# A change to a kernel

A Trainium2 kernel in Tile for eight cores. Each change is traced through the code before it is run; then its result is given, and at the end why.

## The inputs

From the reference program:

~~~python
D_MODEL = 2048
BATCH = 1
SEQ = 256
DEPTH = 2
N_MIXERS = 2
GRID_W = 64
NORM_EPS = 1e-6
MLSTM_HEADS = 4
MLSTM_V_DIM = D_MODEL // MLSTM_HEADS
MLSTM_QK_DIM = MLSTM_V_DIM // 2
MLSTM_CHUNK = 128
MLSTM_F_BIAS_LO = 3.0
MLSTM_F_BIAS_HI = 6.0
MLSTM_IN = 2 * MLSTM_HEADS * MLSTM_QK_DIM + 2 * MLSTM_HEADS * MLSTM_V_DIM + 4 * MLSTM_HEADS
ATTN_HEAD_DIM = 128
ATTN_Q_HEADS = D_MODEL // ATTN_HEAD_DIM
ATTN_KV_HEADS = 4
ATTN_GROUPS = ATTN_Q_HEADS // ATTN_KV_HEADS
ATTN_Q_BLOCK = 128
ROPE_THETA = 10000.0
ATTN_IN = (ATTN_Q_HEADS + 2 * ATTN_KV_HEADS) * ATTN_HEAD_DIM
PEER_HEADS = 8
PEER_N_KEYS = 128
PEER_EXPERTS = PEER_N_KEYS ** 2
PEER_TOPK = 16
PEER_QUERY_DIM = 256
PEER_HALF = PEER_QUERY_DIM // 2
PEER_TOKEN_BLOCK = 128
PEER_V_SCALE = PEER_HEADS ** -0.5
kernel_name = "hybrid_mlstm_axialgqa_peer_encoder"
_drawn_inputs = setup_float32
def setup_float32(seed: int = 0) -> dict:
    key = jax.random.key(0)
    ks = jax.random.split(key, 17)
    n_a = (DEPTH + N_MIXERS - 1) // N_MIXERS
    n_b = DEPTH // N_MIXERS
    f32 = jnp.float32
    nrm = lambda k, shape, scale: jax.random.normal(k, shape, f32) * scale
    gain = lambda k, shape: 1.0 + 0.05 * jax.random.normal(k, shape, f32)
    nq = ATTN_Q_HEADS * ATTN_HEAD_DIM
    f_bias = jnp.linspace(MLSTM_F_BIAS_LO, MLSTM_F_BIAS_HI, MLSTM_HEADS, dtype=f32)
    base = jnp.array([0.0, 1.0, 0.0, 1.0], f32)[:, None] * f_bias[None, :]
    return {
        'x': nrm(ks[0], (BATCH, SEQ, D_MODEL), 1.0),
        'ln_mix': gain(ks[1], (DEPTH, D_MODEL)),
        'ln_ffn': gain(ks[2], (DEPTH, D_MODEL)),
        'mlstm_w_in': nrm(ks[3], (n_a, D_MODEL, MLSTM_IN), D_MODEL ** -0.5),
        'mlstm_gate_bias': base[None] + nrm(ks[4], (n_a, 4, MLSTM_HEADS), 0.1),
        'mlstm_head_norm': gain(ks[5], (n_a, MLSTM_HEADS, MLSTM_V_DIM)),
        'mlstm_w_out': nrm(ks[6], (n_a, MLSTM_HEADS * MLSTM_V_DIM, D_MODEL), (MLSTM_HEADS * MLSTM_V_DIM) ** -0.5),
        'attn_w_in': nrm(ks[7], (n_b, D_MODEL, ATTN_IN), D_MODEL ** -0.5),
        'attn_q_norm': gain(ks[8], (n_b, ATTN_HEAD_DIM)),
        'attn_k_norm': gain(ks[9], (n_b, ATTN_HEAD_DIM)),
        'attn_w_out': nrm(ks[10], (n_b, nq, D_MODEL), nq ** -0.5),
        'peer_wq': nrm(ks[11], (DEPTH, D_MODEL, PEER_HEADS * PEER_QUERY_DIM), D_MODEL ** -0.5),
        'peer_k1': nrm(ks[12], (DEPTH, PEER_N_KEYS, PEER_HALF), PEER_HALF ** -0.5),
        'peer_k2': nrm(ks[13], (DEPTH, PEER_N_KEYS, PEER_HALF), PEER_HALF ** -0.5),
        'peer_u': nrm(ks[14], (DEPTH, PEER_EXPERTS, D_MODEL), D_MODEL ** -0.5),
        'peer_v': nrm(ks[15], (DEPTH, PEER_EXPERTS, D_MODEL), PEER_V_SCALE),
    }
def setup_float32(seed=0):
    import zlib
    import numpy as np
    out = dict(_drawn_inputs(seed))
    spreads = {}
    factors = {'attn_q_norm': 4.857, 'attn_k_norm': 4.643}
    for name, (base, spread) in spreads.items():
        noise = np.random.default_rng([zlib.crc32(name.encode()), seed]).standard_normal(out[name].shape)
        drawn = base * np.exp(spread * noise) if base else spread * noise
        out[name] = __import__('jax').numpy.asarray(drawn.astype(out[name].dtype))
    for name, factor in factors.items():
        out[name] = (out[name] * factor).astype(out[name].dtype)
    return out
def setup_inputs():
    return {k: jnp.asarray(v).astype(jnp.bfloat16) for k, v in setup_float32(0).items()}
~~~

## The kernel

This version passes the check below. Parts that the changes do not touch are left out, as marked.

~~~python
import numpy as np
import concourse.bass as bass
import concourse.tile as tile
from concourse import mybir
from concourse.masks import make_identity
AF = mybir.ActivationFunctionType
ALU = mybir.AluOpType
AX = mybir.AxisListType
BF = mybir.dt.bfloat16
F32 = mybir.dt.float32
F16 = mybir.dt.float16
I32 = mybir.dt.int32
ALLG = [list(range(8))]
EPS = 1e-6
ENG = {mybir.EngineType.PE, mybir.EngineType.Activation, mybir.EngineType.DVE, mybir.EngineType.Pool, mybir.EngineType.SP}
SH8 = ("core_a", "core_b", "hbm")
GROUPS = [(0, 1, 16, 0), (1, 1, 8, 16), (2, 1, 5, 24), (3, 1, 4, 29), (4, 1, 3, 33), (5, 3, 2, 36), (8, 8, 1, 42)]
NC = 50
NSLOT = 12
def input_shard_spec():
    return {
        "mlstm_head_norm": (None, ("core_a", "core_b"), "hbm"),
        "peer_wq": (None, None, SH8),
        "peer_u": (None, SH8, None),
        "peer_v": (None, SH8, None),
    }
def kernel(tc, ins, outs):
    nc = tc.nc
    K(tc, nc, ins, outs[0]).run()
class Carve:
    def __init__(self, pool, tag, bufs, kb=4):
        self.pool, self.tag, self.bufs, self.size = pool, tag, bufs, kb * 1024
        self.left, self.cur = 0, None
    def tile(self, shape, dt, **kw):
        size = 2 if dt in (BF, F16) else 4
        n = 1
        for d in shape[1:]:
            n *= d
        nb = (n * size + 31) // 32 * 32
        if nb > self.left:
            self.cur = self.pool.tile([128, self.size // 2], BF, tag=self.tag, bufs=self.bufs, name="carve")
            self.left = self.size
        o = (self.size - self.left) // 2
        self.left -= nb
        v = self.cur[0:shape[0], o:o + n * size // 2]
        if dt != BF:
            v = v.bitcast(dt)
        if len(shape) > 2:
            names = ["a", "b", "c", "d"][:len(shape) - 1]
            v = v.rearrange("p (%s) -> p %s" % (" ".join(names), " ".join(names)),
                            **{m: d for m, d in zip(names[1:], shape[2:])})
        return v
class K:
    def __init__(self, tc, nc, ins, out):
        self.tc, self.nc, self.ins, self.out = tc, nc, ins, out
        self.fq = []
        self.ugate = self.uhold = None
    def run(self):
        tc = self.tc
        with (
            tc.sbuf_pool(name="cst", bufs=1) as self.cst,
            tc.sbuf_pool(name="wk", bufs=1) as self.wk,
            tc.sbuf_pool(name="slab", bufs=1) as self.slab,
            tc.psum_pool(name="ps", bufs=1) as self.pp,
            tc.manual_schedule(engines=ENG),
        ):
            self.body()
    def mm(self):
        return self.pp.tile([128, 512], F32, tag="mm", bufs=4, name="mm")
    def gp(self):
        return self.pp.tile([128, 512], F32, tag="g", bufs=2, name="gps")
    def trp(self, shape, dt=F32):
        return self.pp.tile(shape, dt, tag="tr", bufs=2, name="tr")
    def slot(self, shape, dt=BF, name="slot"):
        return self.slab.tile(shape, dt, tag="slot", bufs=NSLOT, name=name)
    def sm(self, n, name, bufs=2):
        return self.wk.tile([128, n], F32, tag=name, bufs=bufs, name=name)
    def bcast(self, dst, src, pattern):
        tc = self.tc
        with tc.collective(replica_groups=ALLG, shared_outs=[dst], sems=1) as cc:
            (recv,) = cc.sems
            kw = dict(repeat=pattern) if pattern[0] == "R" and "(S" not in pattern else dict(rearrange=pattern)
            inc = cc.remote_dma_broadcast_einops(dst, src, remote_sem=recv, **kw)
            cc.wait_inc(recv, inc, acquire=[dst])
    def ag(self, dst, src):
        self.bcast(dst.bitcast(I32), src.bitcast(I32), "R p f -> S p R f")
    def a2a(self, dst, src):
        self.bcast(dst, src, "R p (S f) -> S p R f")
    def rsqrt(self, out, ss, n, scale=None, mix=()):
        mix = list(mix)
        go = lambda: mix and mix.pop(0)()
        v = self.nc.vector
        cols = out.shape[-1]
        x = self.sm(4, "rq_x")[:, 0:cols]
        y = self.sm(4, "rq_y")[:, 0:cols]
        t = self.sm(4, "rq_t")[:, 0:cols]
        v.tensor_scalar(x, ss, -0.5 / n if scale is None else scale, -0.5 * EPS, op0=ALU.mult, op1=ALU.add)
        go()
        v.tensor_scalar(y.bitcast(I32), x.bitcast(I32), -0.5, 0x5F3759DF - 2 ** 22 - 2 ** 30, op0=ALU.mult, op1=ALU.add)
        go()
        for it in range(2):
            if cols == 1:
                v.scalar_tensor_tensor(t, in0=y, scalar=y, in1=x, op0=ALU.mult, op1=ALU.mult)
            else:
                v.tensor_tensor(t, y, y, op=ALU.mult)
                go()
                v.tensor_tensor(t, t, x, op=ALU.mult)
                go()
            v.scalar_tensor_tensor(out if it == 1 else y, in0=t, scalar=1.5, in1=y, op0=ALU.add, op1=ALU.mult)
    def split_hl(self, hi, lo, ps, g=None):
        nc = self.nc
        nc.scalar.activation(hi, ps, AF.Copy, scale=1.0 if g is None else g)
        nc.vector.scalar_tensor_tensor(lo, in0=ps, scalar=1.0 if g is None else g, in1=hi, op0=ALU.mult, op1=ALU.subtract)
    def busy(self, n):
        t = self.mm()
        for _ in range(n):
            self.nc.tensor.matmul(t[:], lhsT=self.idb[:], rhs=self.iorep[:, 0:32, :].rearrange("p a b -> p (a b)"), start=True, stop=True)
    def fill(self, n):
        for _ in range(n):
            if self.fq:
                self.fq.pop(0)()
    def consts(self):
        nc, cst, ins = self.nc, self.cst, self.ins
# ... lines 124 to 126 left out
        self.x = self.wk.tile([128, 2, 2048], BF, tag="ge", name="x")
# ... lines 128 to 130 left out
        gr = cst.tile([16, 128], BF, name="gr")
        nc.sync.dma_start(out=gr[0:16, :], in_=ins["ln_mix"][0].rearrange("(k p) -> k p", p=128))
        self.idb = cst.tile([128, 128], BF, name="idb")
        make_identity(nc, self.idb[:])
        self.idf = cst.tile([128, 128], F32, name="idf")
        make_identity(nc, self.idf[:])
        self.gr = gr
        self.gcol = cst.tile([128, 22], F32, name="gcol")
        self.warm = cst.tile([128, 1], F32, name="warm")
        self.eps = cst.tile([128, 1], F32, name="eps")
        nc.gpsimd.memset(self.eps[:], EPS)
        self.zrow = cst.tile([2, 256], F32, name="zrow")
        nc.gpsimd.memset(self.zrow[:], 0.0)
        self.nsel = cst.tile([2, 2, 128], F32, name="nsel")
        nc.gpsimd.memset(self.nsel[:], -1.0)
        nc.gpsimd.affine_select(self.nsel[:], self.nsel[:], pattern=[[1, 2], [0, 128]], base=0, channel_multiplier=-1,
                                compare_op=ALU.is_equal, fill=0.0)
        cv = self.cv_un = Carve(self.wk, "ev", 2, 5)
        self.trif = cv.tile([128, 256], F32, name="trif")
        nc.gpsimd.memset(self.trif[:], 1.0)
        nc.gpsimd.affine_select(self.trif[:], self.trif[:], pattern=[[1, 256]], base=0, channel_multiplier=-1,
                                compare_op=ALU.is_ge, fill=0.0)
        self.trib = cv.tile([128, 256], F32, name="trib")
        nc.gpsimd.memset(self.trib[:], 1.0)
        nc.gpsimd.affine_select(self.trib[:], self.trib[:], pattern=[[-1, 256]], base=128, channel_multiplier=1,
                                compare_op=ALU.is_ge, fill=0.0)
    def consts_pool(self):
        nc, cst = self.nc, self.cst
        self.iorep = cst.tile([128, 128, 16], BF, name="iorep")
        nc.gpsimd.iota(self.iorep[:], pattern=[[1, 128], [0, 16]], base=0, channel_multiplier=0,
                       allow_small_or_imprecise_dtypes=True)
        self.jrev = cst.tile([128, 128], I32, name="jrev")
        nc.gpsimd.iota(self.jrev[:], pattern=[[-1, 128]], base=127, channel_multiplier=0)
        self.crev = cst.tile([128, NC], I32, name="crev")
        nc.gpsimd.iota(self.crev[:], pattern=[[-1, NC]], base=63, channel_multiplier=0)
    def gain_loads(self):
        nc, ins = self.nc, self.ins
        self.gown = self.cst.tile([3, 256], BF, name="gown")
        for row, nm, L in ((0, "ln_ffn", 0), (1, "ln_mix", 1), (2, "ln_ffn", 1)):
            src = ins[nm][L].rearrange("(p r c) -> r p c", p=4, r=8)
            nc.sync.dma_start(out=self.gown[row:row + 1, :].rearrange("o (p c) -> o p c", p=4), in_=src[bass.ds(self.pid_s, 1)])
    def key_loads(self):
        self.kn = []
        for L in range(2):
            for h, nm in enumerate(("peer_k1", "peer_k2")):
                kn = self.wk.tile([128, 128], BF, name=f"kn{L}{h}")
                self.nc.sync.dma_start(out=kn[:], in_=self.ins[nm][L])
                self.kn.append(kn)
    def consts2(self):
# ... lines 180 to 184 left out
        self.aiota = cst.tile([128, 16, 32], BF, name="aiota")
# ... lines 186 to 188 left out
        for L in range(2):
            kt = cst.tile([128, 2, 128], BF, name=f"kT{L}")
# ... lines 191 to 195 left out
        self.idh = cst.tile([128, 128], F16, name="idh")
        nc.vector.tensor_copy(self.idh[:], self.idb[:])
    def load_wout(self, src, name, eng=None, pid=None, t=None, gate=None):
        if t is None:
            t = self.slot([128, 16, 256], name=name)
        v = src.rearrange("(k q) (p r c) -> q k p r c", q=128, p=4, r=8)
        for p in range(4):
            ld = (eng or self.nc.sync).dma_start(out=t[:, :, p * 64:(p + 1) * 64],
                                   in_=v[:, :, p, bass.ds(self.pid_s if pid is None else pid, 1), :].rearrange("q k o c -> q k (o c)"))
            if gate is not None and p == 0:
                self.after(ld, gate)
        return t
    def load_perm(self, t, src, eng=None, whole=False):
        v = src.rearrange("(p r d j) c -> p d r j c", p=4, r=8, j=2)
        for p in range(4):
            o = t[p * 32:(p + 1) * 32].rearrange("q (r j) c -> q r j c", j=2)
            if whole:
                (eng or self.nc.sync).dma_start(out=o, in_=v[p])
                continue
            for j in range(2):
                self.nc.sync.dma_start(out=o[:, :, j, :], in_=v[p][:, :, j, :])
    def load_wq(self, L, eng=None):
        t = self.slot([128, 16, 256], name="wq")
        self.load_perm(t, self.ins["peer_wq"][L], eng, whole=True)
        return t
    def u_load(self, L, i):
        un = self.slab.tile([128, 8, 512], BF, tag="un", bufs=2, name="un")
        gate, self.ugate = self.ugate, None
        v = self.ins["peer_u"][L, i * 256:(i + 1) * 256, :].rearrange("(g e) (p c) -> p e g c", e=32, p=4)
        for p in range(4):
            ld = self.nc.sync.dma_start(out=un[p * 32:(p + 1) * 32], in_=v[p])
            if gate is not None and p == 0:
                self.after(ld, gate)
        return un
    def u_start(self, L, n=8):
        self.ut = [None] * n
        uns = [None] * n
        def load(i):
            uns[i] = self.u_load(L, i)
        def piece(i, q):
            def f():
                if q == 0:
                    self.ut[i] = self.slot([128, 8, 256, 2], name="ut")
                for g in (2 * q, 2 * q + 1):
                    self.nc.vector.transpose(self.ut[i][:].rearrange("p r e j -> p r (e j)").bitcast(F32)[:, :, g * 32:g * 32 + 32],
                                             uns[i][:, g, :].bitcast(F32).rearrange("p (r d) -> p r d", r=8))
                if q == 3 and i + 2 < n:
                    if self.uhold is None:
                        load(i + 2)
                    else:
                        self.uhold.append(lambda: load(i + 2))
            return f
# ... lines 248 to 250 left out
    def u_lhs(self, ut, i, b):
        return ut[i // 2][:, b // 2, (i % 2) * 128:(i % 2) * 128 + 128, b % 2]
    def after(self, inst, dep):
        self.tc.add_manual_dep(
            inst.ins, dep.ins.name,
            mybir.DependencyInfo(mybir.DependencyClass.Sync, mybir.DependencyReason.DATA), reason="pacing")
    def load_v(self, L, i, gate=None):
        vt = self.slot([128, 2, 2048], name="vt")
        v = self.ins["peer_v"][L, i * 256:(i + 1) * 256, :].rearrange("(h p) d -> p h d", p=128)
        for h in range(2):
            ld = self.nc.sync.dma_start(out=vt[:, h, :], in_=v[:, h, :])
            if gate is not None:
                self.after(ld, gate)
        return vt
    def share(self, xc, grow, prev=None):
        nc, wk = self.nc, self.wk
        xs = xc
        n = 512 if prev is None else 256
        pay = wk.tile([128, 514], BF, tag="pay", bufs=2, name="pay")
        if prev is not None:
            xs = wk.tile([128, 256], F32, tag="xs", bufs=2, name="xs")
            nc.vector.tensor_scalar(xs[:], xc[:], prev, None, op0=ALU.mult)
        tp = [self.trp([128, 128]) for _ in range(2)]
        sq = wk.tile([128, 256], BF, tag="sq", bufs=2, name="sq")
        nc.scalar.activation(sq[:], xc[:], AF.Square, accum_out=pay[:, n:n + 2].bitcast(F32))
        xv = xs[:].rearrange("t (j c) -> t j c", j=2)
        for j in range(2):
            nc.tensor.transpose(tp[j][:], xv[:, j, :], self.idf[:])
        for j in range(2):
            g = self.gcol[:, grow + j:grow + j + 1]
            if prev is None:
                self.split_hl(pay[:, j * 128:(j + 1) * 128], pay[:, 256 + j * 128:256 + (j + 1) * 128], tp[j][:], g)
            elif j == 0:
                nc.vector.tensor_scalar(pay[:, 0:128].bitcast(F16), tp[0][:], g, None, op0=ALU.mult)
            else:
                nc.scalar.activation(pay[:, 128:256].bitcast(F16), tp[1][:], AF.Copy, scale=g)
        ev = wk.tile([128, 8, n + 2], BF, tag="ev", bufs=2, name="ev")
        self.ag(ev[:], pay[:, 0:n + 2])
        return ev
    def rms(self, ev, inv_prev=None):
        nc = self.nc
        n = ev.shape[-1] - 2
        ss = self.sm(1, "ss")
        self.gate = nc.vector.tensor_reduce(ss[:], ev[:, :, n:n + 2].bitcast(F32).rearrange("p r o -> p (r o)"), axis=AX.X, op=ALU.add)
        rstd = self.sm(1, "rstd", 4)
        self.rsqrt(rstd[:], ss[:], 2048.0)
        if inv_prev is None:
            return rstd, rstd
        rel = self.sm(1, "rel", 4)
        nc.vector.tensor_tensor(rel[:], inv_prev[:], rstd[:], op=ALU.mult)
        return rstd, rel
    def inverse(self, rstd):
        r = self.sm(1, "inv", 4)
        self.nc.vector.reciprocal(r[:], rstd[:])
        return r
    def peer(self, L, evs, wq, vt, early_loads, late_loads, hooks, after_tile, inv_prev=(None, None)):
        nc, wk = self.nc, self.wk
        hl = L == 0
        ut = self.ut
        xdt = BF if hl else F16
        xn = wk.tile([128, 16, 256], xdt, tag="xn", name="xn")
        nparts = 2 if hl else 1
        qTs, rels, rstds, scs = [], [], [], []
        cv = Carve(wk, "B", 3)
        part = lambda a, n, b: (evs[a][:, b // 2, n * 256 + (b % 2) * 128:n * 256 + (b % 2) * 128 + 128]
                                if hl else evs[a][:, b // 2, (b % 2) * 128:(b % 2) * 128 + 128].bitcast(F16))
        tk = [None, None]
        for a in range(2):
# ... lines 319 to 333 left out
            qT = [wk.tile([128, 256], xdt, tag=f"qT{n}", bufs=2, name="qT") for n in range(nparts)]
            if hl:
                self.split_hl(qT[0][:], qT[1][:], qp[:, 0:256])
            else:
                nc.scalar.copy(qT[0][:], qp[:, 0:256])
            sp = self.gp()
# ... lines 340 to 343 left out
            sc = cv.tile([128, 2, 128], F32)
            pc = cv.tile([128, 2, 128], F32)
# ... lines 346 to 348 left out
            rbb = wk.tile([128, 128], F32 if hl else F16, tag="rbb", bufs=2, name="rbb")
# ... lines 350 to 360 left out
        ge = wk.tile([128, 16, 256], BF, tag="ge", name="ge")
        gt = wk.tile([128, 16, 256], BF, tag="gt", name="gt")
        idT = wk.tile([128, 3, 256], BF, tag="idT", name="idT")
# ... lines 364 to 379 left out
        def step(g, n):
            for _ in range(n):
                if next(g, 1) == 1:
                    return
        def ids(a):
            tp = self.trp([128, 3, 128], BF)
            for c in range(3):
                nc.tensor.transpose(tp[:, c, :], ess[a][:, c].rearrange("p r k -> p (r k)"), self.idb[:])
            nc.vector.tensor_copy(idT[:, :, a * 128:(a + 1) * 128], tp[:])
        def prep(m):
            t0 = m * 16
            if m % 2 == 0:
                A = wk.tile([128, 16, 32], BF, tag="A", bufs=2, name="A")
                nc.vector.tensor_tensor(
                    A[:], self.aiota[:], idT[:, 0:1, t0:t0 + 32].broadcast_to([128, 16, 32]), op=ALU.is_equal)
                nc.gpsimd.tensor_tensor(A[:], A[:], idT[:, 2:3, t0:t0 + 32].broadcast_to([128, 16, 32]), op=ALU.mult)
                st["A", m // 2] = A
            B = st["B", m] = wk.tile([128, 128, 16], BF, tag="B", bufs=3, name="B")
            nc.vector.tensor_tensor(B[:], self.iorep[:], idT[:, 1:2, t0:t0 + 16].broadcast_to([128, 128, 16]), op=ALU.is_equal)
        def picks(m):
            t0 = m * 16
            if m % 2 == 0:
                st["g"] = self.gp()
            A, B, g = st["A", m // 2], st["B", m], st["g"]
            for t in range(16):
                o = (m % 2) * 16 + t
                nc.tensor.matmul(g[:, o * 16:o * 16 + 16], lhsT=B[:, :, t], rhs=A[:, :, o], start=True, stop=True)
            if m % 2 == 1:
                nc.scalar.copy(gt[:, :, t0 - 16:t0 + 16], g[:].rearrange("p (t i) -> p i t", i=16))
        def hmul(eng, ta, tb, i0, i1):
            eng.tensor_tensor(ge[:, i0:i1, ta:tb], gt[:, i0:i1, ta:tb], ge[:, i0:i1, ta:tb], op=ALU.mult)
        def spread(a):
            es = wk.tile([128, 3, 8, 16], BF, tag="es", bufs=2, name="es")
            nc.gpsimd.tensor_copy(es[:].rearrange("p c r k -> p r c k"), evi[a][:].rearrange("p r (c k) -> p r c k", k=16))
            ess.append(es)
        act = act_gen()
        for a in range(2):
            t16 = self.topk1(*tk[a])
            pk = self.topk2(t16)
            ev = evi[a] = wk.tile([128, 8, 48], BF, tag="evi", bufs=2, name="evi")
            self.ag(ev[:], pk[:])
            if a == 0:
                spread(0)
            self.fill(2)
            step(act, 64)
        step(act, 16)
        ids(0)
        prep(0)
        prep(1)
        self.fill(40)
        if hl:
            self.u_start(1)
        spread(1)
        step(act, 24)
        ids(1)
        for m in range(8):
            prep(m + 2)
            if m % 2 == 1 or m > 3:
                self.fill(1)
            picks(m)
            if m < 7:
                step(act, 9)
            if m == 5:
                hmul(nc.gpsimd, 0, 64, 0, 12)
        hmul(nc.vector, 64, 128, 0, 12)
        step(act, 256)
        hmul(nc.vector, 0, 128, 12, 16)
        hooks.get("after_act", lambda: None)()
        xo = []
        rcs = [None, None]
        def vgen(a, chunks, first):
            ops = [self.mm() for _ in range(4)]
            rcs[a] = []
            where = {n: (c, c.index(n)) for c in chunks for n in c}
            po = None
            for i, n in [(i, n) for i in range(first) for n in range(4)] + [(i, n) for n in range(4) for i in range(first, 16)]:
                nc.tensor.matmul(ops[n][:], lhsT=ge[:, i, a * 128:(a + 1) * 128],
                                 rhs=vt[i // 2][:, i % 2, n * 512:(n + 1) * 512], start=(i == 0), stop=(i == 15))
                if i == 15:
                    c, k = where[n]
                    kw = lambda t: dict(tag="B", bufs=3) if len(c) > 1 else dict(tag=t, bufs=2)
                    if k == 0:
                        po = wk.tile([128, 8, len(c), 64], BF, name="po", **kw("pT"))
                    e = nc.vector.tensor_copy if len(chunks) == 1 and n % 2 == 0 else nc.scalar.copy
                    cp = e(po[:, :, k, :], ops[n][:].rearrange("t (r c) -> t r c", r=8))
                    if a == 1:
                        self.ugate = cp
                    if k == len(c) - 1:
                        rc = wk.tile([128, 8, len(c) * 64], BF, name="rc", **kw("p"))
                        self.a2a(rc[:], po[:].rearrange("t r p c -> t (r p c)"))
                        rcs[a].append((rc, c[0], len(c)))
                yield
        def total(a):
            sp = self.gp()
            for k, (rc, p0, np_) in enumerate(rcs[a]):
                for r in range(8):
                    mm = nc.tensor.matmul(sp[:, p0 * 64:(p0 + np_) * 64], lhsT=self.idb[:], rhs=rc[:, r, :],
                                          start=(r == 0 and k == 0), stop=(r == 7), skip_group_check=True)
                    if r == 0 and k == 0:
                        self.gate = mm
            x = wk.tile([128, 256], F32, tag="xo", bufs=4, name="xo")
            nc.vector.tensor_tensor(x[:].rearrange("t (j p d) -> t p j d", j=2, p=4),
                                    sp[:, 0:256].rearrange("t (p d j) -> t p j d", p=4, j=2),
                                    self.xres[a][:].rearrange("t (j p d) -> t p j d", j=2, p=4), op=ALU.add)
            return x
        def vlast():
            todo = []
            for a in range(2):
                for n in range(4):
                    o = self.mm()
                    for i in range(16):
# ... lines 491 to 494 left out
                        if i == 15:
                            po = wk.tile([128, 512], BF, tag="pT", bufs=2, name="po")
                            nc.scalar.copy(po[:], o[:])
                            rc = wk.tile([128, 8, 64], BF, tag="p", bufs=2, name="rc")
# ... lines 499 to 501 left out
            todo.pop(0)()
        v0 = vgen(0, ((0, 1, 2, 3),), 16) if hl else vlast()
        for m in range(8, 16):
            if m + 2 < 16:
                prep(m + 2)
            self.fill(1)
            picks(m)
            step(v0, 7)
            if m == 11:
                hmul(nc.gpsimd, 128, 192, 0, 16)
        hmul(nc.vector, 192, 256, 0, 16)
        if not hl:
            step(v0, 1000)
            return
        hooks.get("after_h", lambda: None)()
        hooks.get("after_g", lambda: None)()
        self.fill(2)
        step(v0, 64)
        self.fill(3)
        v1 = vgen(1, ((0, 1, 2), (3,)), 8)
        step(v1, 14)
        xo.append(total(0))
        hooks.get("after_rc", lambda: None)()
        step(v1, 6)
        st0 = after_tile(0, xo[0])
        self.fill(4)
        self.uhold = []
        self.fill(1)
        hooks.get("in_v1", lambda x: None)(st0)
        step(v1, 64)
        for f in self.uhold:
            f()
        self.uhold = None
        w = hooks.get("wait1", lambda x: iter(()))(st0)
        next(w, 1)
        xo.append(total(1))
        st1 = after_tile(1, xo[1])
# ... lines 539 to 541 left out
    def topk1(self, sc, pc):
        nc = self.nc
        nc.vector.scalar_tensor_tensor(pc.bitcast(I32), in0=sc.bitcast(I32), scalar=-128,
                                       in1=self.jrev[:].unsqueeze(1).broadcast_to([128, 2, 128]),
                                       op0=ALU.bitwise_and, op1=ALU.bitwise_or)
        t16 = self.wk.tile([128, 2, 16], F32, tag="t16", bufs=2, name="t16")
        for h in range(2):
            nc.vector.max(t16[:, h, 0:8], pc[:, h, :])
            nc.vector.match_replace(sc[:, h, :], t16[:, h, 0:8], pc[:, h, :], -3e38)
            nc.vector.max(t16[:, h, 8:16], sc[:, h, :])
        return t16
    def topk2(self, t16):
        nc, wk = self.nc, self.wk
        pk = wk.tile([128, 48], BF, tag="pk", bufs=2, name="pk")
        li = wk.tile([128, 2, 16], I32, tag="li", name="li")
        nc.vector.tensor_scalar(li[:], t16[:].bitcast(I32), 127, None, op0=ALU.bitwise_and)
        lf = wk.tile([128, 2, 16], F32, tag="lf", name="lf")
        nc.vector.tensor_scalar(lf[:, 0, :], li[:, 0, :], -128.0, 127.0 * 128.0, op0=ALU.mult, op1=ALU.add)
        nc.vector.tensor_scalar(lf[:, 1, :], li[:, 1, :], -1.0, 127.0, op0=ALU.mult, op1=ALU.add)
        cand = wk.tile([128, NC], F32, tag="cand", name="cand")
        ec = wk.tile([128, NC], F32, tag="ec", name="ec")
        for (a0, na, nb, off) in GROUPS:
# ... lines 564 to 567 left out
            elif nb == 1:
                o = lambda t: t[:, off:off + na]
                i0 = lambda t: t[:, 0, a0:a0 + na]
                i1 = lambda t: t[:, 1, 0:1].broadcast_to([128, na])
            else:
                o = lambda t: t[:, off:off + na * nb].rearrange("p (x y) -> p x y", x=na)
                i0 = lambda t: t[:, 0, a0:a0 + na].unsqueeze(2).broadcast_to([128, na, nb])
# ... lines 575 to 577 left out
        cp = wk.tile([128, NC], F32, tag="cp", name="cp")
        nc.vector.scalar_tensor_tensor(cp[:].bitcast(I32), in0=cand[:].bitcast(I32), scalar=-64, in1=self.crev[:],
                                       op0=ALU.bitwise_and, op1=ALU.bitwise_or)
        top = wk.tile([128, 16], F32, tag="top", name="top")
        ef = wk.tile([128, 16], F32, tag="ef", name="ef")
        junk = wk.tile([128, 16, NC], F32, tag="B", bufs=3, name="junk")
        gs, ng = self.sm(1, "gs"), self.sm(1, "ng")
        gt = wk.tile([128, 16], F32, tag="gtop", name="gtop")
# ... lines 586 to 596 left out
        ei = wk.tile([128, 16], I32, tag="ei", name="ei")
        nc.vector.tensor_copy(ei[:], ef[:])
        e1 = wk.tile([128, 2, 16], I32, tag="e1", name="e1")
# ... lines 600 to 603 left out
    def mlstm(self):
        nc, wk, ins, cst = self.nc, self.wk, self.ins, self.cst
# ... lines 606 to 610 left out
        def win(pr, kh):
            t = self.slot([128, 4, 2, 512], name="win")
            t = t[:].rearrange("p a b c -> p (a b c)").rearrange("p (k j c) -> p k j c", k=8, j=2)
            for j in range(2):
                c = 128 if pr == 0 else 256
                nc.sync.dma_start(out=t[:, :, j, 0:c], in_=wseg[:, kh * 8:kh * 8 + 8, bass.ds(offs[pr * 2 + j], c)])
            wt[(pr, kh)] = t
        win(0, 0)
        wg = wk.tile([128, 16, 16], BF, tag="sq", bufs=2, name="wg")
        nc.sync.dma_start(out=wg[:], in_=w[:, 6144:6160].rearrange("(k p) c -> p k c", p=128))
        gb = cst.tile([128, 16], BF, name="gb")
# ... lines 622 to 626 left out
        hn = wk.tile([128, 256], BF, tag="hn", name="hn")
# ... lines 628 to 631 left out
        xh = wk.tile([128, 16, 256], BF, tag="gt", name="xh")
        xl = wk.tile([128, 16, 256], BF, tag="xn", name="xl")
        ss = wk.tile([128, 2], F32, tag="ss0", name="ss0")
        for a in range(2):
            sq = wk.tile([128, 2048], BF, tag="B", bufs=3, name="sqx")
            nc.scalar.activation(sq[:], x[:, a, :], AF.Square, accum_out=ss[:, a:a + 1])
        tps = []
        for q in range(4):
            tp = self.pp.tile([128, 4, 2, 128], BF, tag="mm", bufs=4, name="xtp")
# ... lines 641 to 653 left out
        rstd = wk.tile([128, 2], F32, tag="rstd0", name="rstd0")
# ... lines 655 to 663 left out
        def qk(ks):
            for k in ks:
                for j in range(2):
                    for n, xx in enumerate((xh, xl)):
                        nc.tensor.matmul(pq[:, j * 256:(j + 1) * 256], lhsT=wt[(0, k // 8)][:, k % 8, j, 0:128], rhs=xx[:, k, :],
                                         start=(k == 0 and j == 0 and n == 0), stop=(k == 15 and n == 1), skip_group_check=True)
        po = [self.mm() for _ in range(2)]
        def vo_gen():
            for a in range(2):
                for k in range(16):
                    for n, xx in enumerate((xh, xl)):
                        nc.tensor.matmul(po[a][:], lhsT=xx[:, k, a * 128:(a + 1) * 128],
                                         rhs=wt[(1, k // 8)][:, k % 8].rearrange("p j c -> p (j c)"),
                                         start=(k == 0 and n == 0), stop=(k == 15 and n == 1))
                        yield
        vo_it = vo_gen()
        def vo(n):
            for _ in range(n):
                next(vo_it, None)
        qk(range(0, 12))
        gall = wk.tile([128, 2, 4, 4], F32, tag="gall", name="gall")
        for a in range(2):
            nc.vector.scalar_tensor_tensor(gall[:, a].rearrange("p g h -> p (g h)"), in0=gp[:, a, :], scalar=rstd[:, a:a + 1],
                                           in1=gb[:], op0=ALU.mult, op1=ALU.add)
        gsel = wk.tile([128, 2, 4], F32, tag="gsel", name="gsel")
        nc.vector.tensor_copy(gsel[:], gall[:, :, :, bass.ds(self.pid_v // 2, 1)].rearrange("p a g o -> p a (g o)"))
        gv = gsel[:].rearrange("p a (d c) -> p a d c", c=2)
        self.fill(2)
        fab = wk.tile([128, 2, 2], F32, tag="fab", name="fab")
        nc.scalar.activation(fab[:], gv[:, :, :, 1], AF.Abs)
        nc.scalar.activation(fab[:], fab[:], AF.Exp, scale=-1.0)
        nc.scalar.activation(fab[:], fab[:], AF.Ln, bias=1.0)
        lfc = wk.tile([128, 2, 2], F32, tag="lfc", name="lfc")
        nc.vector.scalar_tensor_tensor(lfc[:], in0=gv[:, :, :, 1], scalar=0.0, in1=fab[:], op0=ALU.min, op1=ALU.subtract)
        self.fill(2)
        trf, one, trb = trif[:, 0:128], trif[:, 128:256], trib[:, 128:256]
        bp = self.trp([128, 2, 2])
        nc.tensor.matmul(bp[:, 0, 0:1], lhsT=trf, rhs=lfc[:, 0, 0:1], start=True, stop=True)
        nc.tensor.matmul(bp[:, 1, 0:1], lhsT=one, rhs=lfc[:, 0, 0:1], start=True, stop=False)
        nc.tensor.matmul(bp[:, 1, 0:1], lhsT=trf, rhs=lfc[:, 1, 0:1], start=False, stop=True)
        nc.tensor.matmul(bp[:, 0, 1:2], lhsT=trb, rhs=lfc[:, 0, 1:2], start=True, stop=False)
        nc.tensor.matmul(bp[:, 0, 1:2], lhsT=one, rhs=lfc[:, 1, 1:2], start=False, stop=True)
        nc.tensor.matmul(bp[:, 1, 1:2], lhsT=trb, rhs=lfc[:, 1, 1:2], start=True, stop=True)
        bcol = wk.tile([128, 2, 2], F32, tag="bcol", name="bcol")
        nc.vector.tensor_copy(bcol[:], bp[:])
        acol = wk.tile([128, 2, 2], F32, tag="acol", name="acol")
        nc.vector.tensor_tensor(acol[:], gv[:, :, :, 0], bcol[:], op=ALU.subtract)
        qk(range(12, 16))
        cvb = Carve(self.wk, "B", 3)
        qT, kT = cvb.tile([128, 256], F32), cvb.tile([128, 256], F32)
        nc.scalar.copy(qT, pq[:, 0:256])
        nc.scalar.copy(kT, pq[:, 256:512])
        self.fill(1)
        ar = self.trp([2, 256])
        for a in range(2):
            nc.tensor.transpose(ar[0:2, a * 128:(a + 1) * 128], acol[:, a, :], self.idf[:])
        mrow = wk.tile([2, 2, 256], F32, tag="mrow", name="mrow")
        nc.vector.tensor_tensor_scan(mrow[:, 0, :], ar[:], self.zrow[:], 0.0, op0=ALU.max, op1=ALU.max)
        nc.vector.tensor_tensor_scan(mrow[:, 1, ::-1], ar[:, ::-1], self.zrow[:], 0.0, op0=ALU.max, op1=ALU.max)
        rb = self.gp()
        for a in range(2):
            nc.tensor.matmul(rb[:, a * 128:(a + 1) * 128], lhsT=rstd[:, a:a + 1].broadcast_to([128, 128]),
                             rhs=self.idf[:], start=True, stop=True)
        vo(4)
        sev = []
        for s in range(2):
            sp = self.mm()
            nc.tensor.matmul(sp[:, 0:256], lhsT=kT[:, s * 128:(s + 1) * 128], rhs=qT, start=True, stop=True)
            pay = wk.tile([128, 514], BF, tag="pay", bufs=2, name="pay")
            nc.scalar.copy(pay[:, 0:512].bitcast(F32), sp[:, 0:256])
            ev = wk.tile([128, 8, 512], BF, name="sev", **(dict(tag="ev", bufs=2) if s == 0 else dict(tag="ge")))
            self.ag(ev[:], pay[:, 0:512])
            sev.append(ev)
            vo(2)
        self.fill(1)
        mb = self.gp()
        for d in range(2):
            nc.tensor.matmul(mb[:, d * 256:(d + 1) * 256], lhsT=self.nsel[:, d, :], rhs=mrow[:, d, :], start=True, stop=True)
        mc = self.trp([128, 2, 2])
        for a in range(2):
            for d in range(2):
                nc.tensor.matmul(mc[:, a, d:d + 1], lhsT=mrow[:, d, a * 128:(a + 1) * 128], rhs=self.nsel[:, d, 0:1], start=True, stop=True)
        flo = wk.tile([128, 2, 2], F32, tag="flo", name="flo")
        rs16 = wk.tile([128, 2], F32, tag="rs16", name="rs16")
        nc.vector.tensor_scalar(rs16[:], rstd[:], 1.0 / 16.0, None, op0=ALU.mult)
        W = {}
        for d in range(2):
            for s in range(2):
                lo, n = ((s * 128, 256 - s * 128) if d == 0 else (0, (s + 1) * 128))
                e = cv.tile([128, n], F32)
                nc.vector.tensor_scalar(e, mb[:, d * 256 + lo:d * 256 + lo + n], acol[:, s, d:d + 1], 0.0, op0=ALU.add, op1=ALU.min)
                nc.scalar.activation(e, e, AF.Exp)
                W[(d, s)] = (e, lo, n)
        nc.vector.tensor_tensor(flo[:], mc[:], bcol[:], op=ALU.subtract)
        nc.scalar.activation(flo[:], flo[:], AF.Exp)
        for d in range(2):
            for s in range(2):
                e, lo, n = W[(d, s)]
                mk = trif[:, 0:n] if d == 0 else trib[:, 256 - n:256]
                nc.gpsimd.tensor_tensor(e, e, mk, op=ALU.mult)
                nc.vector.tensor_tensor(e, e, rb[:, lo:lo + n], op=ALU.mult)
        vo(24)
        self.consts_pool()
        self.fill(2)
        self.gain_loads()
        self.key_loads()
        cv = cvb
        vv = cv.tile([128, 2, 257], F32)
        nc.gpsimd.memset(vv[:, :, 256:257], 1.0)
        so = cv.tile([128, 2, 256], F32)
        h = cv.tile([128, 2, 256], F32)
        h5 = wk.tile([128, 256], F32, tag="h5", name="h5")
        nc.gpsimd.tensor_scalar(h5[:], hn[:], 0.5, None, op0=ALU.mult)
        rhalf = wk.tile([128, 2], F32, tag="rhalf", name="rhalf")
        nc.vector.tensor_scalar(rhalf[:], rstd[:], 0.5, None, op0=ALU.mult)
        ss2 = cv.tile([128, 2, 256], F32)
        for s in range(2):
            pair = sev[s][:, bass.ds(self.pid_v // 2 * 2, 2), :].bitcast(F32)
            nc.vector.tensor_tensor(ss2[:, s, :], pair[:, 0, :], pair[:, 1, :], op=ALU.add)
            for d in range(2):
                e, lo, n = W[(d, s)]
                nc.vector.scalar_tensor_tensor(e, in0=ss2[:, s, lo:lo + n], scalar=rs16[:, s:s + 1], in1=e, op0=ALU.mult, op1=ALU.mult)
        for a in range(2):
            nc.vector.tensor_scalar(vv[:, a, 0:256], po[a][:, 0:256], rstd[:, a:a + 1], None, op0=ALU.mult)
            nc.scalar.activation(so[:, a, :], po[a][:, 256:512], AF.Tanh, scale=rhalf[:, a:a + 1])
            if a == 0:
                vo(64)
                self.fill(5)
                self.wo0 = self.load_wout(ins["mlstm_w_out"][0], "wo0", nc.scalar, self.pid_a)
                self.xres = []
                xc0 = cst.tile([128, 2, 256], BF, name="xc0")
                xcv = ins["x"][0].rearrange("(a t) (p r c) -> t a p r c", t=128, p=4, r=8)
                for b in range(2):
                    nc.scalar.dma_start(out=xc0[:, b, :].rearrange("t (p c) -> t p c", p=4),
                                        in_=xcv[:, b, :, bass.ds(self.pid_a, 1), :].rearrange("t p o c -> t p (o c)"))
                    self.xres.append(xc0[:, b, :].rearrange("t (p d j) -> t j p d", p=4, j=2))
                self.wq0 = self.load_wq(0)
        evs = []
        for a in range(2):
            nps = []
            dn = wk.tile([128, 2], F32, tag="dn", bufs=2, name="dn")
            for d in range(2):
                np_ = self.mm()
                ss_ = [0] if (d == 0 and a == 0) else ([1] if (d == 1 and a == 1) else [0, 1])
                for ii, s in enumerate(ss_):
                    e, lo, n = W[(d, s)]
# ... lines 810 to 821 left out
            pay = wk.tile([128, 514], BF, tag="pay", bufs=2, name="pay")
# ... lines 823 to 827 left out
            sq = wk.tile([128, 256], BF, tag="sq", bufs=2, name="sq")
            nc.scalar.activation(sq[:], h[:, a, :], AF.Square, accum_out=pay[:, 512:514].bitcast(F32))
            ev = wk.tile([128, 8, 514], BF, tag="ev", bufs=2, name="ev")
# ... lines 831 to 834 left out
    def mlstm_out(self, a, ev, wo, xc):
        nc, wk = self.nc, self.wk
        ops = [self.mm() for _ in range(2)]
        for hh in range(4):
            for n in range(2):
                for k in range(4):
                    kk = hh * 4 + k
                    nc.tensor.matmul(ops[hh // 2][:, (hh % 2) * 256:(hh % 2) * 256 + 256],
                                     lhsT=ev[:, kk // 2, n * 256 + (kk % 2) * 128:n * 256 + (kk % 2) * 128 + 128], rhs=wo[:, kk, :].rearrange("q (p d j) -> q j p d", p=4, j=2),
                                     start=(n == 0 and k == 0 and hh % 2 == 0), stop=(n == 1 and k == 3), skip_group_check=True)
        rh = self.sm(4, "rh")
        sv = ev[:, :, 512:514].bitcast(F32).rearrange("p (h two) o -> p h (two o)", two=2)
        nc.vector.tensor_tensor(rh[:], sv[:, :, 0], sv[:, :, 1], op=ALU.add)
        self.rsqrt(rh[:], rh[:], 512.0)
        self.fill(2 if a == 0 else 1)
        xo = wk.tile([128, 256], F32, tag="xo", bufs=4, name="xo")
        for hh in range(4):
            v4 = lambda t: t.rearrange("t (j p d) -> t j p d", j=2, p=4)
            nc.vector.scalar_tensor_tensor(v4(xo[:]), in0=v4(ops[hh // 2][:, (hh % 2) * 256:(hh % 2) * 256 + 256]),
                                           scalar=rh[:, hh:hh + 1], in1=xc if hh == 0 else v4(xo[:]), op0=ALU.mult, op1=ALU.add)
        return xo
    def rope_consts(self):
        nc, ins, wk = self.nc, self.ins, self.wk
        n_freq = 32
        t = np.arange(256)
        fr = (10000.0 ** (-np.arange(n_freq, dtype=np.float32) / n_freq)).astype(np.float32)
# ... lines 861 to 863 left out
        rp = wk.tile([128, 2048], F32, tag="xn", name="rope")
# ... lines 865 to 871 left out
    def rope_tables(self):
        nc, tb = self.nc, self.ropetb
        cs_t, gq = self.rope_in
        for a in range(2):
            for hd in range(3):
                g = gq[:, 0 if hd < 2 else 1, :].rearrange("p (f two) -> p f two", two=2)
                for w, (par, c) in enumerate(((0, 0), (1, 1), (0, 1), (1, 0))):
                    nc.gpsimd.tensor_tensor(tb[:, a, hd, w, :], g[:, :, par], cs_t[:, a, c, :], op=ALU.mult)
    def load_attn_q(self):
        tq = self.wk.tile([128, 16, 256], BF, tag="gt", name="awq")
        self.load_perm(tq, self.ins["attn_w_in"][0][:, bass.ds(self.pid_s * 256, 256)])
        return tq
    def load_attn_k(self):
        kvh = self.pid_s // 2
        tk = self.slot([128, 16, 2, 128], name="awk")
        for sg in range(2):
            self.load_perm(tk[:, :, sg, :], self.ins["attn_w_in"][0][:, bass.ds(kvh * 128 + 2048 + sg * 512, 128)])
        return tk
    def attn_mm(self, pj, ev, aw, b0, b1):
        nc = self.nc
        for b in range(b0, b1):
            lh = ev[:, b // 2, (b % 2) * 128:(b % 2) * 128 + 128].bitcast(F16)
            nc.tensor.matmul(pj[:, 0:256], lhsT=lh, rhs=aw[0][:, b, :], start=(b == 0), stop=(b == 15), skip_group_check=True)
            nc.tensor.matmul(pj[:, 256:512], lhsT=lh, rhs=aw[1][:, b].rearrange("p s c -> p (s c)"), start=False, stop=(b == 15),
                             skip_group_check=True)
    def attn_norm(self, a, pj, rel):
        nc, wk, at, tb = self.nc, self.wk, self.at, self.ropetb
# ... lines 899 to 901 left out
        for hd in range(3):
            sq = wk.tile([128, 256], BF, tag="sq", bufs=2, name="sq")
# ... lines 904 to 923 left out
    def attn_begin(self):
        cv = Carve(self.wk, "B", 3)
        self.at = dict(qk=cv.tile([128, 3, 128], F32), tA=[cv.tile([128, 3, 64], F32) for _ in range(2)],
                       tB=[cv.tile([128, 3, 64], F32) for _ in range(2)], qr=cv.tile([128, 3, 128], F16),
                       vv=cv.tile([128, 2, 128], BF), qT=cv.tile([128, 3, 256], F16))
    def attn_tiles(self):
# ... lines 930 to 939 left out
        for a in range(2):
            nm, sm = self.sm(2, "nm"), self.sm(2, "smx")
            nc.vector.tensor_reduce(nm[:], sps[a], axis=AX.X, op=ALU.max, negate=True)
            p = wk.tile([128, 2, 256], BF, tag="p", bufs=2, name="p")
# ... lines 944 to 946 left out
        for a in range(2):
            p, sm = pss[a]
            pay = wk.tile([128, 514], BF, tag="pay", bufs=2, name="pay")
# ... lines 950 to 952 left out
            pT = wk.tile([128, 2, 2, 128], BF, tag="pT", bufs=2, name="pT")
# ... lines 954 to 962 left out
            eo = wk.tile([128, 8, 256], BF, tag="ev", bufs=2, name="ev")
# ... lines 964 to 966 left out
    def attn_out(self, eo, wo, xc):
        nc, wk = self.nc, self.wk
        op = self.mm()
        for k in range(16):
            nc.tensor.matmul(op[:, 0:256], lhsT=eo[:, k // 2, (k % 2) * 128:(k % 2) * 128 + 128],
                             rhs=wo[:, k, :].rearrange("q (p d j) -> q j p d", p=4, j=2),
                             start=(k == 0), stop=(k == 15))
        xo = wk.tile([128, 256], F32, tag="xo", bufs=4, name="xo")
        nc.vector.tensor_tensor(xo[:], op[:, 0:256], xc[:], op=ALU.add)
        return xo
    def body(self):
        nc, wk, ins = self.nc, self.wk, self.ins
        self.consts()
        evh = self.mlstm()
        vt0 = []
        ev1 = []
        for a in range(2):
            xo = self.mlstm_out(a, evh[a], self.wo0, self.xres[a])
            self.xres[a] = xo
            ev1.append(self.share(xo, 16))
        self.fill(3)
        early = [lambda i=i: vt0.append(self.load_v(0, i, self.gate)) for i in range(2)]
        late = []
        box = {}
        def vload(lst, L, i, gate=False):
            return lambda: lst.append(self.load_v(L, i, self.pkgate if gate else None))
        def set_(k, f):
            def g():
                box[k] = f()
            return g
        late = {0: [vload(vt0, 0, 2)], 1: [vload(vt0, 0, 3, True)], 2: [vload(vt0, 0, 4, True)], 4: [vload(vt0, 0, 5)],
                5: [vload(vt0, 0, 6), vload(vt0, 0, 7)]}
        keep = {}
        def in_v1(ev):
            keep["r"] = self.rms(ev, self.cur_inv[0])
        def wait1(ev):
            self.attn_begin()
            pj = keep["pj"] = self.mm()
            self.attn_mm(pj, ev, (box["awq"], box["awk"]), 0, 8)
            self.fill(2)
            yield
            self.attn_mm(pj, ev, (box["awq"], box["awk"]), 8, 16)
# ... lines 1009 to 1023 left out
        inv2 = [self.inverse(r) for r in r2]
        self.fill(3)
        ev3 = []
        for a in range(2):
            x3 = self.attn_out(eo[a], wo1, self.xres[a])
            self.xres[a] = x3
            ev3.append(self.share(x3, 20, r2[a][:, 0:1]))
            self.fill(1)
        vt1 = []
        early = [lambda: vt1.append(self.load_v(1, 0, self.gate))]
# ... lines 1034 to 1036 left out
        def final(a, n, rc):
            sp = self.gp()
            for r in range(8):
                nc.tensor.matmul(sp[:, 0:64], lhsT=self.idb[:], rhs=rc[:, r, :], start=(r == 0), stop=(r == 7))
            xb = wk.tile([128, 64], BF, tag="sq", bufs=2, name="xb")
            nc.vector.tensor_tensor(xb[:].rearrange("t (d j) -> t j d", j=2), sp[:, 0:64].rearrange("t (d j) -> t j d", j=2),
                                    self.xres[a][:].rearrange("t (j p d) -> t p j d", j=2, p=4)[:, n], op=ALU.add)
            f = wk.tile([128, 8, 64], BF, tag="ev", bufs=2, name="fin")
            self.ag(f[:], xb[:])
            nc.sync.dma_start(out=self.out[0, a * 128:(a + 1) * 128, n * 512:(n + 1) * 512], in_=f[:].rearrange("t r c -> t (r c)"))
        self.peer(1, ev3, wq1, vt1, early, late, {}, final, inv_prev=inv2)
~~~

## The check

Each version is built for the chip and then run in the instruction-level simulator with its race detector on. The run must end, and the outputs must be finite and agree with the reference within bounds. A version can fail by a data race, a semaphore race, a deadlock, NaN or inf, wrong values, a read of memory that it has not written, or a refusal by the build. The simulator fills memory that was never written with NaN and refuses most reads of bytes that still belong to an earlier tile. Tile gives a tile its slot at its first write; tiles of one tag take their slots in the order in which the code first writes them, while other ready work may be reordered; a deadlock over slots is found when the kernel is built.

## Change 1, to the kernel above

~~~diff
--- before.py
+++ after.py
@@ -420,7 +420,7 @@
             self.ag(ev[:], pk[:])
             if a == 0:
                 spread(0)
-            self.fill(2)
+            self.fill(1)
             step(act, 64)
         step(act, 16)
         ids(0)
@@ -434,7 +434,7 @@
         ids(1)
         for m in range(8):
             prep(m + 2)
-            if m % 2 == 1 or m > 3:
+            if m > 0:
                 self.fill(1)
             picks(m)
             if m < 7:
@@ -515,9 +515,9 @@
             return
         hooks.get("after_h", lambda: None)()
         hooks.get("after_g", lambda: None)()
-        self.fill(2)
+        self.fill(4)
         step(v0, 64)
-        self.fill(3)
+        self.fill(4)
         v1 = vgen(1, ((0, 1, 2), (3,)), 8)
         step(v1, 14)
         xo.append(total(0))
@@ -688,14 +688,14 @@
         gsel = wk.tile([128, 2, 4], F32, tag="gsel", name="gsel")
         nc.vector.tensor_copy(gsel[:], gall[:, :, :, bass.ds(self.pid_v // 2, 1)].rearrange("p a g o -> p a (g o)"))
         gv = gsel[:].rearrange("p a (d c) -> p a d c", c=2)
-        self.fill(2)
+        self.fill(4)
         fab = wk.tile([128, 2, 2], F32, tag="fab", name="fab")
         nc.scalar.activation(fab[:], gv[:, :, :, 1], AF.Abs)
         nc.scalar.activation(fab[:], fab[:], AF.Exp, scale=-1.0)
         nc.scalar.activation(fab[:], fab[:], AF.Ln, bias=1.0)
         lfc = wk.tile([128, 2, 2], F32, tag="lfc", name="lfc")
         nc.vector.scalar_tensor_tensor(lfc[:], in0=gv[:, :, :, 1], scalar=0.0, in1=fab[:], op0=ALU.min, op1=ALU.subtract)
-        self.fill(2)
+        self.fill(4)
         trf, one, trb = trif[:, 0:128], trif[:, 128:256], trib[:, 128:256]
         bp = self.trp([128, 2, 2])
         nc.tensor.matmul(bp[:, 0, 0:1], lhsT=trf, rhs=lfc[:, 0, 0:1], start=True, stop=True)
@@ -713,7 +713,7 @@
         qT, kT = cvb.tile([128, 256], F32), cvb.tile([128, 256], F32)
         nc.scalar.copy(qT, pq[:, 0:256])
         nc.scalar.copy(kT, pq[:, 256:512])
-        self.fill(1)
+        self.fill(0)
         ar = self.trp([2, 256])
         for a in range(2):
             nc.tensor.transpose(ar[0:2, a * 128:(a + 1) * 128], acol[:, a, :], self.idf[:])
@@ -735,7 +735,7 @@
             self.ag(ev[:], pay[:, 0:512])
             sev.append(ev)
             vo(2)
-        self.fill(1)
+        self.fill(3)
         mb = self.gp()
         for d in range(2):
             nc.tensor.matmul(mb[:, d * 256:(d + 1) * 256], lhsT=self.nsel[:, d, :], rhs=mrow[:, d, :], start=True, stop=True)
@@ -764,7 +764,7 @@
                 nc.vector.tensor_tensor(e, e, rb[:, lo:lo + n], op=ALU.mult)
         vo(24)
         self.consts_pool()
-        self.fill(2)
+        self.fill(4)
         self.gain_loads()
         self.key_loads()
         cv = cvb
@@ -788,7 +788,7 @@
             nc.scalar.activation(so[:, a, :], po[a][:, 256:512], AF.Tanh, scale=rhalf[:, a:a + 1])
             if a == 0:
                 vo(64)
-                self.fill(5)
+                self.fill(8)
                 self.wo0 = self.load_wout(ins["mlstm_w_out"][0], "wo0", nc.scalar, self.pid_a)
                 self.xres = []
                 xc0 = cst.tile([128, 2, 256], BF, name="xc0")
@@ -846,7 +846,7 @@
         sv = ev[:, :, 512:514].bitcast(F32).rearrange("p (h two) o -> p h (two o)", two=2)
         nc.vector.tensor_tensor(rh[:], sv[:, :, 0], sv[:, :, 1], op=ALU.add)
         self.rsqrt(rh[:], rh[:], 512.0)
-        self.fill(2 if a == 0 else 1)
+        self.fill(3)
         xo = wk.tile([128, 256], F32, tag="xo", bufs=4, name="xo")
         for hh in range(4):
             v4 = lambda t: t.rearrange("t (j p d) -> t j p d", j=2, p=4)
@@ -984,7 +984,7 @@
             xo = self.mlstm_out(a, evh[a], self.wo0, self.xres[a])
             self.xres[a] = xo
             ev1.append(self.share(xo, 16))
-        self.fill(3)
+        self.fill(4)
         early = [lambda i=i: vt0.append(self.load_v(0, i, self.gate)) for i in range(2)]
         late = []
         box = {}
~~~

### Trace

1. Hunks in order:
   - The top-k loop goes from `fill(2)` to `fill(1)`.
   - The first `m` loop fills when `m > 0` instead of `m % 2 == 1 or m > 3`.
   - After `after_g`, `fill(2)` becomes `fill(4)`, and `fill(3)` after `step(v0, 64)` becomes `fill(4)`.
   - In `mlstm` the fills 2, 2, 1, 1, 2, 5 become 4, 4, 0, 3, 4, 8.
   - In `mlstm_out`, 2 and 1 become 3 and 3.
   - In `body`, `fill(3)` becomes `fill(4)`.
   
   All of them touch only when pieces of `fq` run: VectorE transposes into `ut` (tag `slot`, 12 buffers) from `un` (2 buffers), and sync loads of `un`. No shape, index or operand changes.

2. What a piece does. `piece(i, q)` with q == 0 takes a new tile, `self.ut[i] = self.slot([128, 8, 256, 2], name="ut")`. It issues two `nc.vector.transpose` into it, and at q == 3 calls `load(i + 2)`. Eight tiles times four pieces is 32 pieces. Piece number 4i is the first write of `ut[i]`. The enqueueing lines of `u_start` are left out. The count below takes pieces in order, i major, as `load(i + 2)` at q == 3 requires.

3. Layer 0, in `mlstm`. Do more early pieces overrun 12 slots? Old pieces before `wo0`: 2+2+1+1+2+5 = 13, so ut0..3. New: 4+4+0+3+4+8 = 23, so ut0..5 (piece 20 starts ut5). With the four `win` tiles that is 10, then `wo0` 11 and `wq0` 12. The `vo` calls before them are 4+2+2+24+64, which covers the 64 steps of `vo_gen`, so the `win` reads also precede `wo0` in PE order. This fits.

4. Layer 0 up to `peer`. `mlstm_out` adds 6 (29 pieces, ut7 begun at piece 28) and `body` adds 4, which drains the 32. Slots: 8 ut + `wo0` + `wq0` = 10. `wo0` is last read in `mlstm_out`. The two early `load_v` tiles then make 8+1+2 = 11. Later `vt` tiles come from hooks in `act_gen`, which is left out. `ut` is complete earlier than before, so no activation step meets a missing `ut[i]`. The smaller `fill(1)` and `fill(40)` find an empty list. A shortage is not visible here.

5. `un` reuse in layer 0: `load(i+2)` follows the four transposing pieces of `i` in program order, and Tile orders the write after those reads. Running it sooner only moves the wait. This closes.

6. Layer 1 pieces. `self.u_start(1)` runs after `self.fill(40)`, so the count restarts at 0. Old: m = 1, 3, 4, 5, 6, 7 gives 6; m = 8..15 gives 8, total 14. `fill(2)` makes 16 before `step(v0, 64)`, so pieces 0..15, exactly ut1[0..3]. New: m = 1..7 gives 7, plus 8 is 15. `fill(4)` makes 19, so pieces 0..18 run before `step(v0, 64)`. Piece 16 is the first write of ut1[4].

7. Who holds the slots at piece 16? `vt0` has eight tiles: two early, then indices 2, 3, 4, 5, 6, 7 from `late`. All are read again by `v1 = vgen(1, ...)` through `rhs=vt[i // 2][...]`, so none is free. ut1[0..3] are read only in the second `peer`. Eight plus four is 12, equal to `NSLOT = 12`. Any further weight tile that the hooks take only makes it tighter. So ut1[4] must wait for a `vt` tile, the soonest being vt[0], whose last reads are the `v1` matmuls for i = 0 and 1 over all four n.

8. Would the older order not deadlock as well? There, piece 16 sits in `fill(3)`, after `step(v0, 64)`. VectorE then waits in its queue while PE runs `v1`. With `first` = 8 the i = 0, 1 matmuls are the first eight steps, and they need `ge` and four `mm` tiles, whose evacuations already stand in front of the blocked transpose. PE goes on, vt[0] is released, and the transpose runs. So waiting on a later matmul is harmless there.

9. The new order. `v0` had 8 × `step(v0, 7)` = 56 steps of 64. With `first` = 16 the order is i major, so steps 56..63 are i = 14 and 15. The evacuations happen only at i == 15, with `e = nc.vector.tensor_copy if len(chunks) == 1 and n % 2 == 0 else nc.scalar.copy`. `v0` has one chunk, so n = 0 and n = 2 are VectorE copies. They are now issued after `self.fill(4)`, behind the ut1[4] transposes. The Trainium skill's PSUM page states that the VectorE queue is strict FIFO, and `tc.manual_schedule(engines=ENG)` covers DVE.

10. Does `v1` need those copies? `ops = [self.mm() for _ in range(4)]`, and `mm` has 4 buffers, all held by `v0`'s four accumulators. `v1`'s first matmul into ops[0] needs one of them released. ACT can free only n = 1 and n = 3. The reads of vt[0] span all four n, so all four banks are required. The n = 0 and 2 copies sit behind the transpose.

11. The cycle: ut1[4] transpose (VectorE) → release of vt[0] → `v1` matmuls i = 0, 1 for n = 0..3 (PE) → four free `mm` buffers → `v0` copies n = 0, 2 (VectorE) → behind the ut1[4] transpose. Could another tile free a slot instead? Layer 0 `ut` tiles are already finished (`step(act, 256)`) and not counted in the 12. `vt[1..7]` have their last reads later still in `v1`. Nothing breaks the cycle.

12. Remaining places. `uhold`: new counts are 23 before `v1`, `fill(4)` 27, `fill(1)` 28. Piece 23 (i = 5, q = 3) now runs with `uhold` None and calls `load(7)` directly. `uns[7]` is set before piece 28. By then `v1` has made 20 steps, below 32, so no a = 1 copy has set `ugate`. This is sound by itself. In the first `m` loop the fifth piece, ut1[1], moves from m = 6 to m = 5. The number of activation steps per tile is in `act_gen`, left out, so no claim is made there.

13. Weighing: no data, index or synchronisation fault shows, since Tile orders every moved access. The fault is the slot wait of step 11. It holds on every schedule because VectorE order is fixed by the program. Its residue of doubt is the unseen enqueue lines of `u_start` and the hook bodies. Pieces added ahead of the 32 would have to number three or more to push ut1[4] past `step(v0, 64)`. The forecast is a deadlock over slots, found when the kernel is built.

Verdict before the run: it deadlocks (chance of passing: 7 in 100).

### Result

The version deadlocked.

~~~text
concourse.bass_interp.DeadlockException: Deadlock detected!
Tile mm_2073 (needed by I-2077, InstMatmult from kernel.py::456) is waiting for a slot of tag 'mm' (without tag= or offset=, a tile's tag is its name) of pool 'ps' (bufs=4); all of that tag's slots are held by mm_1774, mm_1776, mm_2071, mm_2072.
Tile ut_2032 (needed by I-2033, InstStreamTranspose from kernel.py::240) is waiting for a slot of tag 'slot' of pool 'slab' (bufs=12); all of that tag's slots are held by ut_1487, ut_1627, ut_1787, ut_1912, vt_1081, vt_1084, vt_1209, vt_1246, vt_1342, vt_1437, vt_1547, vt_1550.
Tile un_2059 (needed by I-2060, InstDMACopy from kernel.py::226) is waiting for a slot of tag 'un' (without tag= or offset=, a tile's tag is its name) of pool 'slab' (bufs=2); all of that tag's slots are held by un_1881, un_2027.
If the tiles on a line above must be live at the same time, raise bufs= for their tag or give some of them another tag.
Core 0, ins I-2034, InstStreamTranspose from kernel.py::240 deadlocked waiting for instruction I-2033, InstStreamTranspose from kernel.py::240 to start in instruction I-2034
Core 0, ins I-2035, InstStreamTranspose from kernel.py::240 deadlocked waiting for instruction I-2034, InstStreamTranspose from kernel.py::240 to start in instruction I-2035
Core 0, ins I-2045, InstTensorCopy from kernel.py::464 deadlocked waiting for instruction I-2038, InstStreamTranspose from kernel.py::240 to start in instruction I-2045
Core 0, ins I-2049, InstTensorCopy from kernel.py::464 deadlocked waiting for instruction I-2045, InstTensorCopy from kernel.py::464 to start in instruction I-2049
Core 0, ins I-2053, InstRemoteDMABroadcastHostgenTriggerAnt from kernel.py::80 deadlocked waiting for instruction I-2045, InstTensorCopy from kernel.py::464 to start in instruction I-2053
Core 0, ins I-2054, InstRegisterAlu from kernel.py::80 deadlocked waiting for instruction I-2053, InstRemoteDMABroadcastHostgenTriggerAnt from kernel.py::80 to start in instruction I-2054
[cut]
~~~

## Why change 1 failed

Another version passed the same check. Against the failing version:

~~~diff
--- before.py
+++ after.py
@@ -515,16 +515,16 @@
             return
         hooks.get("after_h", lambda: None)()
         hooks.get("after_g", lambda: None)()
-        self.fill(4)
+        self.fill(1)
         step(v0, 64)
-        self.fill(4)
+        self.fill(6)
         v1 = vgen(1, ((0, 1, 2), (3,)), 8)
         step(v1, 14)
         xo.append(total(0))
         hooks.get("after_rc", lambda: None)()
         step(v1, 6)
         st0 = after_tile(0, xo[0])
-        self.fill(4)
+        self.fill(5)
         self.uhold = []
         self.fill(1)
         hooks.get("in_v1", lambda x: None)(st0)
~~~

Before `step(v0, 64)`, the new counts run 7 pieces for `m > 0`, 8 for m = 8..15 and then `fill(4)`. That is 19 pieces, 0..18. Piece 16 first writes ut1[4], which is ut_2032. All 12 `slot` buffers are held by four `ut` and eight `vt`, as the message lists.

Pieces 16..18 are six VectorE transposes, I-2033 to I-2038. The `v0` evacuations for n = 0 and 2, which `n % 2 == 0` sends to VectorE, are I-2045 and I-2049. They come behind those transposes; I-2045 waits for I-2038. So mm_1774 and mm_1776 stay held.

ACT likely freed the n = 1 and 3 tiles, and `v1` took mm_2071 and mm_2072. Its third accumulator, mm_2073, gets no slot. Yet vt[0] is released only after `v1` reads it for all four n, which closes the circle. un_2059 is a consequence.

Two rules decide the case: VectorE's order, which `tc.manual_schedule(engines=ENG)` fixes as the code writes it, and the slot counts, from the code and the message.

In the repair, `fill(1)` gives 15 + 1 = 16, so ut1[4] moves to `fill(6)`, behind the copies. This is a cure by order. In the first kernel 6 + 8 + 2 = 16 gave the same protection.

On a chip. The build stops while the instructions are being ordered, so no program exists and nothing reaches a chip.

The trace in hindsight. The forecast was right. Steps 9 to 11 decided it: the n = 0 and 2 copies stand behind the ut1[4] transposes, while `v1` needs four `mm` tiles to release vt[0]. 

Step 2 rested on the left-out enqueue lines of `u_start`, and step 7 partly on unseen hook bodies. The message settles both where it matters: six transposes (pieces 16, 17, 18) come before the `v0` copies, and the twelve holders are exactly four `ut` and eight `vt`. The claims of step 12 on `uhold` and `load(7)` are not tested by the failing build. In the repaired version piece 23 also runs before `self.uhold = []` (16 + 6 + 5 = 27), and that version passes.

To carry over. When filler work is moved earlier on an in-order engine, count which piece first writes a tile of a full tag. Then check whether the release of that slot needs PSUM evacuations issued later on the same engine.
